# A change to a kernel

A Trainium2 kernel in raw Bass. Each change is traced through the code before it is run; then its result is given, and at the end why.

## The inputs

From the reference program:

~~~python
D_MODEL = 1024
BATCH = 1
SEQ = 512
DEPTH = 2
DEC_BATCH = 8
DEC_SEQ = 4
PAST_LEN = 2048
PAGE_SIZE = 128
N_META = 16
BLOCK = 128
META_PAD = BLOCK - N_META
CHUNK_A = 128
CHUNK_C = 64
H_A = 4
DK_A = 128
DV_A = 128
H_B = 8
DH_B = 64
H_C = 4
DK_C = 128
DV_C = 256
GATE_RANK = 16
GATE_TAU = 16.0
SB_BIAS_INIT = -6.5
D_FF = 4 * D_MODEL
N_EVEN = (DEPTH + 1) // 2
N_ODD = DEPTH // 2
MIX_EVEN = H_A * DV_A + H_B * DH_B
MIX_ODD = H_C * DV_C
EVEN_SPLITS = (H_A * DK_A, H_A * DK_A, H_A * DV_A, H_A * DV_A, H_A, H_A, H_B * DH_B, H_B * DH_B, H_B * DH_B)
ODD_SPLITS = (H_C * DK_C, H_C * DK_C, H_C * DV_C, H_C * DV_C, GATE_RANK)
EVEN_IN = sum(EVEN_SPLITS)
ODD_IN = sum(ODD_SPLITS)
EPS = 1e-6
kernel_name = "hybrid_mlstm_stickbreak_gla_decode_step"
f32 = jnp.float32
_drawn_inputs = setup_inputs
def setup_inputs(seed: int = 0) -> dict:
    key = jax.random.key(seed)
    ks = jax.random.split(key, 24)
    n_pages = PAST_LEN // PAGE_SIZE
    n_pool = (DEC_BATCH * n_pages * 5) // 4
    nrm = jax.random.normal
    page_table = jax.random.permutation(ks[8], n_pool)[:DEC_BATCH * n_pages].reshape(DEC_BATCH, n_pages).astype(jnp.int32)
    b_gate_even = jnp.concatenate([0.1 * nrm(ks[12], (N_EVEN, H_A)), 3.0 + 0.1 * nrm(ks[13], (N_EVEN, H_A))], axis=-1)
    return {
        "x_prompt": nrm(ks[0], (BATCH, SEQ, D_MODEL), f32),
        "x_sample": nrm(ks[1], (DEC_BATCH, DEC_SEQ, D_MODEL), f32),
        "cache_sb_k": nrm(ks[2], (N_EVEN, n_pool, PAGE_SIZE, H_B, DH_B), f32),
        "cache_sb_v": nrm(ks[3], (N_EVEN, n_pool, PAGE_SIZE, H_B, DH_B), f32),
        "state_mlstm_c": nrm(ks[4], (N_EVEN, DEC_BATCH, H_A, DK_A, DV_A), f32),
        "state_mlstm_n": nrm(ks[5], (N_EVEN, DEC_BATCH, H_A, DK_A), f32),
        "state_mlstm_m": nrm(ks[6], (N_EVEN, DEC_BATCH, H_A), f32),
        "state_gla_s": 0.1 * nrm(ks[7], (N_ODD, DEC_BATCH, H_C, DK_C, DV_C), f32),
        "page_table": page_table,
        "meta_tokens": nrm(ks[9], (N_META, D_MODEL), f32),
        "norm_gains": 1.0 + 0.02 * nrm(ks[10], (DEPTH, 4, D_MODEL), f32),
        "w_in_even": nrm(ks[11], (N_EVEN, D_MODEL, EVEN_IN), f32) * D_MODEL ** -0.5,
        "b_gate_even": b_gate_even,
        "b_sb_even": SB_BIAS_INIT + 0.3 * nrm(ks[23], (N_EVEN, H_B), f32),
        "g_head_even": 1.0 + 0.02 * nrm(ks[14], (N_EVEN, H_A * DV_A), f32),
        "w_out_even": nrm(ks[15], (N_EVEN, MIX_EVEN, D_MODEL), f32) * MIX_EVEN ** -0.5,
        "w_in_odd": nrm(ks[16], (N_ODD, D_MODEL, ODD_IN), f32) * D_MODEL ** -0.5,
        "w_gate_up_odd": nrm(ks[17], (N_ODD, GATE_RANK, H_C * DK_C), f32) * GATE_RANK ** -0.5,
        "b_gate_up_odd": 0.1 * nrm(ks[18], (N_ODD, H_C * DK_C), f32),
        "g_head_odd": 1.0 + 0.02 * nrm(ks[19], (N_ODD, H_C * DV_C), f32),
        "w_out_odd": nrm(ks[20], (N_ODD, MIX_ODD, D_MODEL), f32) * MIX_ODD ** -0.5,
        "w_up": nrm(ks[21], (DEPTH, D_MODEL, D_FF), f32) * D_MODEL ** -0.5,
        "w_down": nrm(ks[22], (DEPTH, D_FF, D_MODEL), f32) * D_FF ** -0.5,
    }
def setup_inputs(seed=0):
    import zlib
    import numpy as np
    out = dict(_drawn_inputs(seed))
    spreads = {}
    factors = {}
    for name, (base, spread) in spreads.items():
        noise = np.random.default_rng([zlib.crc32(name.encode()), seed]).standard_normal(out[name].shape)
        drawn = base * np.exp(spread * noise) if base else spread * noise
        out[name] = __import__('jax').numpy.asarray(drawn.astype(out[name].dtype))
    for name, factor in factors.items():
        out[name] = (out[name] * factor).astype(out[name].dtype)
    return out
~~~

## The kernel

This version passes the check below. Parts that the changes do not touch are left out, as marked.

~~~python
from contextlib import ExitStack
import numpy as np
import concourse.bass as bass
from concourse import mybir
D = 1024
P = 128
KB = D // P
SEQ, N_META, DEC_B, DEC_T = 512, 16, 8, 4
N_SAMP = DEC_B * DEC_T
N_TOK = SEQ + N_SAMP + N_META
HALF = N_TOK // 2
N_TILE = SEQ // P
SAMP0, META0 = SEQ, SEQ + N_SAMP
T4 = N_SAMP + N_META
H_A, H_B, H_C = 4, 8, 4
# ... lines 16 to 25 left out
SLAB = SLAB_TILES * P
MLP_GROUPS = D_FF // 512
S_EVEN, S_OUT, S_MLP, S_ODD = 14, 4, 4 * MLP_GROUPS, 12
SLAB0 = {"even": 0, "out0": 14, "mlp0": 18, "odd": 50, "out1": 62, "mlp1": 66}
# ... lines 30 to 34 left out
C_END = C_QRY + DEC_T
def constants():
# ... lines 37 to 42 left out
    grp = np.where(i[:T4] < N_SAMP, i[:T4] // DEC_T, DEC_B)
# ... lines 44 to 46 left out
    for h in range(H_A):
        c[h, C_SEL + h * P:C_SEL + (h + 1) * P] = 1
    c[:N_SAMP, C_SEQM:C_SEQM + DEC_B] = (i[:N_SAMP, None] // DEC_T) == np.arange(DEC_B)[None, :]
    c[:N_SAMP, C_NEWM:C_NEWM + N_SAMP] = same[:N_SAMP, :N_SAMP] & (i[:N_SAMP, None] < i[None, :N_SAMP])
    c[:, C_HEAD:C_HEAD + H_B] = (i[:, None] % (H_B * DEC_T) // DEC_T) == np.arange(H_B)[None, :]
    c[:, C_QRY:C_QRY + DEC_T] = (i[:, None] % DEC_T) == np.arange(DEC_T)[None, :]
    return c
def reset_row():
    r = np.ones((P, N_TOK), np.float32)
    r[:, 0:SEQ:P] = 0
    r[:, SAMP0:META0:DEC_T] = 0
    r[:, META0] = 0
    return r
def level_masks(n, decode, levels):
    i = np.arange(n)
    out = np.zeros((n, len(levels), n), np.int32)
    for a, w in enumerate(levels):
        m = i[:, None] == i[None, :]
        if w:
            m = (i[:, None] // (2 * w) == i[None, :] // (2 * w)) & (i[:, None] % (2 * w) < w) & (i[None, :] % (2 * w) >= w)
            if 2 * w > DEC_T:
# ... lines 68 to 70 left out
class Own:
    def __init__(self, eng, sem):
        self.eng, self.sem, self.n, self.loop, self.per = eng, sem, 0, 0, 0
    def link(self, ins):
        self.n += 1
        ins.then_inc(self.sem, 1)
        self.eng.wait_ge(self.sem, self.loop + self.n)
    def start(self, i, per):
        self.loop, self.per, self.n0 = i * per, per, self.n
    def end(self, trips):
        assert self.n - self.n0 == self.per, f"steps per iteration: {self.n - self.n0}"
        self.n, self.loop = self.n0 + trips * self.per, 0
def build(nc, x, weights, w_gate, w_gdn, w_gup, k_cache, v_cache, pages, c_in, gla_in, m_in, gains, g_even, g_odd,
          b_gate, b_gup, b_sb, b_sbrow, b_sbcol, const, reset, masks, masks4,
          y_out, kv_out, c_prompt, c_sample, m_prompt, m_sample, s_prompt, s_sample):
# ... lines 86 to 88 left out
    with ctx:
        sbuf0 = (nc.sbuf_base + 63) // 64 * 64
        def at(name, off, shape, dt=f32):
            return nc.alloc_sbuf_tensor_at(name, shape, dt, offset=sbuf0 + off)
        def sem(name):
            return ctx.enter_context(nc.semaphore(name))
        ROW = N_TOK * 4
        o_hT = 0
        o_M = o_hT + KB * ROW
        o_xn = o_M + 24 * ROW
        o_raw = o_xn + KB * ROW
        o_hi = o_raw + 2 * SLAB * 4
        o_lo = o_hi + 2 * SLAB * 4
        o_pj = o_lo + 2 * SLAB * 4
        o_c = o_pj + N_EVEN_BLK * ROW
        o_s = o_c + (C_END * 4 + 31) // 32 * 32
        hT = at("hT", o_hT, [P, KB, N_TOK])
        xhi = at("xhi", o_M, [P, KB, N_TOK], f32r)
        xlo = at("xlo", o_M + KB * ROW, [P, KB, N_TOK], f32r)
        dhi = at("dhi", o_M + 16 * ROW, [P, 4, N_TOK], f32r)
        dlo = at("dlo", o_M + 20 * ROW, [P, 4, N_TOK], f32r)
        xn = at("xn", o_xn, [P, KB, N_TOK])
# ... lines 111 to 113 left out
        pj = at("pj", o_pj, [P, N_EVEN_BLK, N_TOK])
        relu = at("relu", o_pj + 24 * ROW, [P, 2, HALF])
        rsq = at("rsq", o_pj + 25 * ROW, [P, 2, HALF])
        rstd = at("rstd", o_pj + 26 * ROW, [P, 2, HALF])
        cst = at("cst", o_c, [P, C_END])
        gn = at("gn", o_s, [P, 2, 4, KB])
        gev = at("gev", o_s + 256, [P, H_A])
# ... lines 121 to 124 left out
        bg = at("bg", o_s + 512, [H_A, 2])
        nbf = at("nbf", o_s + 544, [H_A, 1])
# ... lines 127 to 130 left out
        mst = at("mst", o_s + 1152, [H_A, DEC_B])
        grow = at("grow", o_s + 1184, [H_A, 2, N_TOK])
        assert sbuf0 + o_s + 1184 + 2 * ROW <= nc.sbuf_usable_end
        ident = cst[:, C_ID:C_ID + P]
        ones = cst[:, C_ONE:C_ONE + P]
        after = cst[:, C_U:C_U + P]
# ... lines 137 to 147 stand in the diff
        den = at("den", o, [P, 5]); o += 32
        rec = at("rec", o, [P, 5]); o += 32
        ssq = at("ssq", o, [P, 5]); o += 32
        rs5 = at("rs5", o, [P, 5]); o += 32
        selh = at("selh", o, [H_A, P]); o += 512
        qkv = at("qkv", o, [P, 3, N_TOK]); o += 3 * ROW
        kw = at("kw", o, [P, 5, P]); o += 2560
        vx = at("vx", o, [P, 5, P + 1]); o += 2624
        dec = at("dec", o, [P, N_TOK]); o += ROW
        sT = at("sT", o, [P, N_TOK]); o += ROW
        Cs = at("Cs", o, [P, 5, P + 1]); o += 2624
        qm = at("qm", o, [P, 288]); o += 1152
        hx = at("hx", o, [P, 5, P + 1]); o += 2624
# ... lines 161 to 175 stand in the diff
        spn = at("spn", o, [N_SAMP, 256]); o += 1024
        assert o <= o_xn
        o = o_raw
        zg = at("zg", o, [P, N_PAGES, ROWN]); o += 2048
        lg = at("lg", o, [P, 2, N_PAGES, ROWN]); o += 4096
        osn = at("osn", o, [P, 256]); o += 1024
        qs = at("qs", o, [P, 4, 40]); o += 640
        assert o <= o_raw + SLAB * 4
        o = o_pj + 4 * ROW
        WZ = 1280
        WA = WZ + SEQ + N_META
        z = at("z", o, [P, WA]); o += 4 * WA
        lz = at("lz", o, [P, WA]); o += 4 * WA
        sp = at("sp", o, [P, WA]); o += 4 * WA
# ... lines 190 to 209 stand in the diff
            v_tr v_ev r_a r_e c0ld m_a m_sq d_q d_z d_sp d_A d_w d_o d_zs d_l d_t d_e a_x a_x2 a_e b_x wgl gd_ps gd_ok g_lg g_nb g_a g_l g_ex g_E g_el g_x g_p g_c grst h_cp h_tr h_kv h_kvs h_S h_t4 h_s0 h_rs h_y h_yt h_mix h_a h_sg h_o h_q h_b sst sfree
            """.split()
        S = {n: sem(n) for n in NAMES}
        def expv(act, out, in_, **k):
            return act.activation(out, in_, ACT.Exp, **k)
        RAW = [sem("raw0"), sem("raw1")]
        CREDIT = 16
        def load_pairs(sp_, first, last):
            with sp_.Fori(first // 2, last // 2) as i:
                for par in range(2):
                    sp_.wait_ge(S["lo"], i * 2 + (par + 1))
                    sp_.dma_start(raw[:, par], weights[bass.ds(i * 2 + par, 1), :, :, :]
                                  .rearrange("a p t c -> (a p) t c")).then_inc(RAW[par], 16)
        def split_hi(act, half_s, par):
            act.wait_ge(RAW[par], half_s * 16 + 16)
            act.activation(whi[:, par], raw[:, par], ACT.Copy).then_inc(S["hi"], 1)
        def split_lo(dve, half_s, par):
            dve.wait_ge(S["hi"], half_s * 2 + (par + 1))
            dve.tensor_tensor(wlo[:, par], raw[:, par], whi[:, par].bitcast(f32), ALU.subtract).then_inc(S["lo"], 1)
        def product(pe, out, par, t, hi, lo, first, last):
            pe.matmul(out, whi[:, par, t, :], hi, start=first, stop=False)
            pe.matmul(out, whi[:, par, t, :], lo, start=False, stop=False)
            return pe.matmul(out, wlo[:, par, t, :], hi, start=False, stop=last)
        NS = {"even": S_EVEN, "out0": S_OUT, "odd": S_ODD, "out1": S_OUT}
        PJ0 = {"even": 0, "out0": S_EVEN, "odd": S_EVEN + S_OUT, "out1": S_EVEN + S_OUT + S_ODD}
        COLS = [slice(0, HALF), slice(HALF, N_TOK)]
        def proj_pe(pe, name):
            s0, n0 = SLAB0[name], PJ0[name]
            with pe.Fori(0, NS[name] // 2) as i:
                for par in range(2):
                    pe.wait_ge(S["lo"], i * 2 + (s0 + par + 3))
                    for f in range(2):
                        for h in range(2):
                            bank = 4 * par + 2 * f + h
                            pe.wait_ge(S[("pj_act", "pj_dve")[h]], i * 4 + (2 * n0 + 2 * par + f + 1 + CREDIT - 4))
                            for k in range(KB):
# ... lines 246 to 270 stand in the diff
            eng.wait_ge(S["pj_dve"], n)
        def mlp_pe(pe, L):
            s0, d0, u0 = SLAB0[f"mlp{L}"], 128 * L + CREDIT, 64 * L
            with pe.Fori(0, MLP_GROUPS) as g:
                for par in range(2):
                    pe.wait_ge(S["lo"], g * 4 + (s0 + par + 3))
                    for f in range(2):
                        for h in range(2):
# ... lines 279 to 283 left out
                            mm.then_inc(S["up_done"], 1)
                for par in range(2):
                    pe.wait_ge(S["lo"], g * 4 + (s0 + par + 5))
                    for h in range(2):
                        if par == 0:
                            pe.wait_ge(S["u_lo"], g * 8 + (u0 + 9 + h))
                        for d in range(4):
# ... lines 291 to 298 left out
                            mm.then_inc(S["dn_done"], 1)
        def mlp_act(act, L):
            s0, d0, u0 = SLAB0[f"mlp{L}"], 128 * L + CREDIT, 64 * L
            def group(g, last=False):
                for par in range(2):
                    if par == 0:
                        act.wait_ge(S["dn_done"], g * 16 + d0)
                    else:
                        act.wait_ge(S["up_done"], g * 8 + (u0 + 4))
                    split_hi(act, g * 2 + (s0 + par + 1) // 2, 1 - par)
                    for f in range(2):
                        for h in range(2):
                            j = 4 * par + 2 * f + h
                            act.wait_ge(S["up_done"], g * 8 + (u0 + j + 1))
# ... lines 313 to 316 left out
                act.wait_ge(S["up_done"], g * 8 + (u0 + 8))
                split_hi(act, g * 2 + (s0 + 2) // 2, 1)
                if not last:
                    act.wait_ge(S["dn_done"], g * 16 + (d0 + 8))
                    split_hi(act, g * 2 + (s0 + 4) // 2, 0)
            with act.Fori(0, MLP_GROUPS - L) as g:
# ... lines 323 to 325 left out
        def mlp_dve(dve, L):
            s0, d0, u0 = SLAB0[f"mlp{L}"], 128 * L + CREDIT, 64 * L
            own.link(dve.memset(pj[:, 0:8, :], 0.0))
            def group(g, last=False):
# ... lines 330 to 340 left out
                for par in range(2):
                    if par == 1 and not last:
                        split_lo(dve, g * 2 + (s0 + 4) // 2, 0)
                    for h in range(2):
                        for d in range(4):
                            dve.wait_ge(S["dn_done"], g * 16 + (d0 + 8 * par + 4 * h + d + 1))
                            y = pj[:, 4 * par + d, COLS[h]]
                            dve.tensor_tensor(y, ps[:, 4 * h + d, 0:HALF], y, ALU.add).then_inc(S["d_dve"], 1)
            with dve.Fori(0, MLP_GROUPS - L) as g:
# ... lines 350 to 388 left out
        def split_x(dve, q):
            for h in range(2):
                dve.wait_ge(S["n_hi"], 2 * q + h + 1)
                dve.tensor_tensor(xlo[:, :, COLS[h]], xn[:, :, COLS[h]], xhi[:, :, COLS[h]].bitcast(f32), ALU.subtract)\
                   .then_inc(S["n_lo"], 1)
        def postnorm_dve(dve, n, L, g):
            for h in range(2):
# ... lines 396 to 400 left out
                dve.tensor_tensor(hT[:, :, COLS[h]], hT[:, :, COLS[h]], xn[:, :, COLS[h]], ALU.add).then_inc(S["n_h"], 1)
# ... lines 402 to 404 left out
        def split_mix_dve(dve, q, parts):
            for j, (src, dst) in enumerate(parts):
                dve.wait_ge(S["n_hi"], 2 * q + j + 1)
                dve.tensor_tensor(xlo[:, dst:dst + 4, :], pj[:, src:src + 4, :], xhi[:, dst:dst + 4, :].bitcast(f32),
                                  ALU.subtract).then_inc(S["n_lo"], 1)
        def gates_pe(pe):
            pe.wait_ge(S["n_xn"], 2)
            pe.wait_ge(S["cld"], 16 * N_CONST)
# ... lines 413 to 415 left out
            mm.then_inc(S["gate"], 1)
            pe.wait_ge(S["gate_ev"], 4)
        def gates_act(act):
            act.wait_ge(S["gate"], 1)
            act.wait_ge(S["rows1"], 1)
            for h in range(2):
                act.activation(grow[:, 0, COLS[h]], ps[0:H_A, 4 + h, 0:HALF], ACT.Identity, bias=bg[:, 0:1])\
                   .then_inc(S["gate_ev"], 1)
# ... lines 424 to 430 stand in the diff
                act.activation(t, src, fn, **kw_).then_inc(S["r_a"], 1)
                act.wait_ge(S["r_a"], k + 1)
            act.wait_ge(S["rows2"], 1)
            for r in (R_W, R_WK, R_T):
                act.activation(rows[:, r, :], rows[:, r, :], ACT.Exp, scale=-1.0 if r == R_T else 1.0)\
                   .then_inc(S["r_e"], 1)
        def rows_dve(dve):
# ... lines 438 to 455 stand in the diff
            own.link(dve.tensor_copy(rows[:, R_M, SAMP0:META0].rearrange("p (s t) -> p s t", t=DEC_T), ext[:, 2, :, 1:5]))
            own.link(dve.tensor_tensor(R(R_RM), R(R_B), R(R_M), ALU.subtract))
            own.link(dve.tensor_tensor(R(R_A), gi, R(R_B), ALU.subtract))
            own.link(dve.memset(rows[:, R_W, META0:N_TOK], 0.0))
            own.link(dve.tensor_copy(rows[:, R_W, 0:P], rows[:, R_M, N_TOK - 1:N_TOK].to_broadcast([H_A, P])))
            chunk = lambda r, a, b: rows[:, r, a:b].rearrange("p (c t) -> p c t", t=P)
            own.link(dve.tensor_copy(chunk(R_W, P, SEQ), chunk(R_M, 0, SEQ - P)[:, :, P - 1:P].to_broadcast([H_A, 3, P])))
            samp = lambda r: rows[:, r, SAMP0:META0].rearrange("p (s t) -> p s t", t=DEC_T)
            own.link(dve.tensor_copy(samp(R_W), ext[:, 2, :, 0:1].to_broadcast([H_A, DEC_B, DEC_T])))
            own.link(dve.tensor_tensor(R(R_W), R(R_W), R(R_RM), ALU.add))
            own.link(dve.tensor_copy(chunk(R_WK, 0, SEQ), chunk(R_RM, 0, SEQ)[:, :, P - 1:P].to_broadcast([H_A, 4, P])))
            own.link(dve.tensor_copy(samp(R_WK), samp(R_RM)[:, :, DEC_T - 1:DEC_T].to_broadcast([H_A, DEC_B, DEC_T])))
# ... lines 468 to 473 stand in the diff
            own.link(dve.tensor_copy(gts[0:T4, 4, :], ps[0:T4, 0, 64:80]))
            own.link(dve.memset(hx[:, :, :], 1.0))
            own.link(dve.memset(hn[:, :, :], 0.0))
            own.link(dve.memset(qm[:, :], 0.0))
# ... lines 478 to 483 stand in the diff
                for q, r in enumerate((R_W, R_A, R_WK, R_T)):
                    mm = pe.transpose(ps[0:n, 0, 16 * c + 4 * q:16 * c + 4 * q + 4], rows[:, r, P * c:P * c + n],
                                      ident[0:H_A, 0:H_A])
            mm.then_inc(S["gt"], 1)
        W_, A_, WK_, EM_ = range(4)
        P1 = P + 1
        def mlstm_dve(dve):
            dve.wait_ge(S["c0ld"], 16)
            with dve.Fori(0, H_A) as i:
# ... lines 493 to 497 left out
                dve.tensor_copy(selh[:, :], cst[0:H_A, bass.ds(i * P + C_SEL, P)])
# ... lines 499 to 501 left out
                dve.tensor_copy(qm[:, :].rearrange("p (s c) -> p s c", c=36)[:, :, 0:4],
                                qkv[:, 0, SAMP0:META0].rearrange("p (s t) -> p s t", t=DEC_T)).then_inc(S["m_cp"], 1)
# ... lines 504 to 510 left out
                dve.tensor_tensor(kwm[:, :, :], kw[0:N_SAMP, 4:5, :].to_broadcast([N_SAMP, DEC_B, P]),
                                  cst[0:N_SAMP, C_SEQM:C_SEQM + DEC_B].rearrange("p (s o) -> p s o", o=1)
                                  .to_broadcast([N_SAMP, DEC_B, P]), ALU.mult).then_inc(S["m_kv"], 1)
# ... lines 514 to 517 left out
                dve.tensor_tensor(sT[:, 0:SEQ], ps[:, 5, :], dec[:, 0:SEQ], ALU.mult)
                dve.tensor_tensor(sT[0:T4, SEQ:N_TOK], ps[0:T4, 6, 0:T4], dec[0:T4, SEQ:N_TOK], ALU.mult)\
# ... lines 520 to 522 left out
                for c in range(4):
                    kv = ps[:, 0, (c + 1) * P1:(c + 2) * P1] if c < 2 else ps[:, 1, (c - 2) * P1:(c - 1) * P1]
                    own.link(dve.scalar_tensor_tensor(Cs[:, c + 1, :], Cs[:, c, :], wdh[:, c:c + 1], kv, ALU.mult, ALU.add))
                dve.tensor_copy(cfin[:, bass.ds(i, 1), :], Cs[:, 4:5, :]).then_inc(S["m_C"], 1)
# ... lines 527 to 531 left out
                own.link(dve.scalar_tensor_tensor(hx[0:N_SAMP, 4, :], ps[0:N_SAMP, 7, 0:P1], gh[0:N_SAMP, 4, W_:W_ + 1],
                                                  hx[0:N_SAMP, 4, :], ALU.mult, ALU.add))
                for s in range(DEC_B):
                    kv = ps[:, 2 + s // 3, (s % 3) * P1:(s % 3 + 1) * P1]
                    st = c0[:, bass.ds(i, 1), s, :].rearrange("p a n -> p (a n)")
                    own.link(dve.scalar_tensor_tensor(st, st, wdh[:, 4 + s:5 + s], kv, ALU.mult, ALU.add))
                for c in range(4):
                    it = ps[:, 0, c * P1:(c + 1) * P1] if c < 3 else ps[:, 1, 0:P1]
                    own.link(dve.scalar_tensor_tensor(hx[:, c, :], it, gh[:, c, W_:W_ + 1], hx[:, c, :], ALU.mult, ALU.add))
# ... lines 541 to 552 left out
                dve.scalar_tensor_tensor(pj[:, bass.ds(i, 1), 0:SEQ].rearrange("p a n -> p (a n)"), ps[:, 7, :],
                                         ghc[:, 0:1], so[:, 0:SEQ],
                                         ALU.mult, ALU.mult)
                own.link(dve.scalar_tensor_tensor(pj[:, bass.ds(i, 1), SEQ:N_TOK].rearrange("p a n -> p (a n)"), ps[:, 2, 0:T4],
                                                  ghc[:, 0:1], so[:, SEQ:N_TOK], ALU.mult, ALU.mult))
                own.end(H_A)
        def mlstm_act(act):
            with act.Fori(0, H_A) as i:
# ... lines 561 to 569 left out
                act.activation(dec[0:T4, SEQ:N_TOK], ps[0:T4, 4, 0:T4], ACT.Exp, bias=gh[0:T4, 4, A_:A_ + 1])\
# ... lines 571 to 579 left out
        def mlstm_pe(pe):
            with pe.Fori(0, H_A) as i:
# ... lines 582 to 589 left out
                pe.matmul(ps[:, 3, :], selh[:, :], rows[:, R_RM, 0:SEQ], start=True, stop=False)
                for c in range(4):
                    pe.matmul(ps[:, 3, c * P:(c + 1) * P], ident, cst[:, C_NEG:C_NEG + P], start=False, stop=c == 3)
                pe.matmul(ps[0:T4, 4, 0:T4], selh[:, 0:T4], rows[:, R_RM, SEQ:N_TOK], start=True, stop=False)
                pe.matmul(ps[0:T4, 4, 0:T4], ident[0:T4, 0:T4], cst[0:T4, C_NEG4:C_NEG4 + T4], start=False, stop=True)
                pe.matmul(ps[:, 4, 64:68], selh[:, :], rows[:, R_W, P - 1:SEQ:P], start=True, stop=True)
                pe.matmul(ps[:, 4, 68:76], selh[:, :], rows[:, R_W, SAMP0 + DEC_T - 1:META0:DEC_T], start=True, stop=True)\
# ... lines 597 to 600 left out
                for s in range(DEC_B):
                    mm = pe.matmul(ps[0:N_SAMP, 7, 0:P1], qm[:, N_SAMP * s:N_SAMP * (s + 1)],
# ... lines 603 to 628 left out
        def new_pe(pe):
# ... lines 630 to 636 left out
            pe.matmul(ps[0:N_SAMP, 5, 0:256], after[0:N_SAMP, 0:N_SAMP], spn[:, :], start=True, stop=True).then_inc(S["d_A"], 1)
# ... lines 638 to 653 left out
        def new_dve(dve):
# ... lines 655 to 680 left out
            dve.tensor_tensor(zn[:, :], zn[:, :], ps[0:N_SAMP, 5, 0:256], ALU.subtract).then_inc(S["d_t"], 1)
# ... lines 682 to 690 left out
        def load_group(sp_, cache, buf, ready, used, i, u, g):
            if buf is vbuf:
                sp_.wait_ge(S[used], i * 8 + (4 * u + g + 1))
                sp_.sem_inc(S["v_turn"], 1)
            for a in range(PG):
                at_ = u * N_PAGES + N_PAGES - 1 - (4 * a + g)
                page = sp_.value_load(ptab[0:1, bass.ds(i * (2 * N_PAGES) + at_, 1)], min_val=0, max_val=N_POOL - 1)
                if a == 0 and buf is kbuf:
                    sp_.wait_ge(S[used], i * 8 + (4 * u + g + 1))
# ... lines 700 to 756 left out
        def page_z_dve(dve, i, u):
# ... lines 758 to 766 left out
            dve.tensor_tensor_scan(f2(ssg), f2(smk), f2(sg), 0.0, ALU.mult, ALU.add).then_inc(S["b_sp"], 1)
# ... lines 768 to 784 left out
        WID = [SEQ - P * k for k in range(4)]
        ZB = [(0, 0), (1, 0), (2, 0), (2, 256)]
        META = slice(WZ, WZ + SEQ)
        METAQ = slice(WZ + SEQ, WA)
# ... lines 789 to 798 left out
        def values_pe(pe, i, u):
# ... lines 800 to 803 left out
            pe.transpose(ps[0:N_META, 7, 384:512], vF[:, META0:N_TOK], ident).then_inc(S["v_tr"], 1)
# ... lines 805 to 808 left out
        def pz_pe(pe, i, u):
# ... lines 810 to 814 left out
            for k in range(4):
                b, c = ZB[k]
                pe.matmul(ps[:, b, c:c + WID[k]], kP[:, P * k:P * k + P], qz[:, j, P * k:SEQ], start=True, stop=True)
            pe.matmul(ps[0:N_META, 3, 0:SEQ], kP[:, META0:N_TOK], qz[:, j, 0:SEQ], start=True, stop=True)
            pe.matmul(ps[0:N_META, 1, 384:400], kP[:, META0:N_TOK], qz[:, j, META0:N_TOK], start=True, stop=True)\
# ... lines 820 to 842 left out
        def psp_dve(dve, i, j):
            dve.wait_ge(S["a_l"], i * 2 + (j + 1))
            for r, c in FULL:
                own.link(dve.scalar_tensor_tensor(sp[r, c], z[r, c], 0.0, lz[r, c], ALU.max, ALU.add))
                own.link(dve.scalar_tensor_tensor(z[r, c], z[r, c], 0.0, lz[r, c], ALU.min, ALU.subtract))
            diag_mask(dve, sp).then_inc(S["a_sp"], 1)
        def suffixes_pe(pe, i, j):
# ... lines 850 to 856 left out
            pe.matmul(ps[0:N_META, 3, 0:SEQ], after[0:N_META, 0:N_META], sp[0:N_META, META], start=True, stop=False)
            for l in range(4):
                pe.matmul(ps[0:N_META, 3, P * l:SEQ], ones[:, 0:N_META], sp[:, KOFF[l]:KOFF[l] + WID[l]],
# ... lines 860 to 877 left out
        def pv_prompt_pe(pe, i, j):
# ... lines 879 to 883 left out
            for k in range(4):
                mm = pe.matmul(ps[:, 4, P * k:SEQ], vP[:, k, :], lz[:, KOFF[k]:KOFF[k] + WID[k]], start=False, stop=k == 3)
            mm.then_inc(S["a_v"], 1)
        def pout_dve(dve, i, j):
# ... lines 888 to 890 left out
            dve.tensor_scalar(blk[:, 0:SEQ], ps[r, 4, :], 1.0, None, ALU.mult)
            dve.tensor_scalar(blk[:, META0:N_TOK], ps[r, 7, 64:64 + N_META], 1.0, None, ALU.mult).then_inc(S["a_o"], 1)
        def turns(eng, step, own_steps=None):
            with eng.Fori(0, 3) as i:
# ... lines 895 to 898 left out
                if own_steps:
                    own.end(3)
            for u in range(2):
                step(3, u, u == 1)
# ... lines 903 to 909 stand in the diff
                    load_k(sp_, i, u + 1, g)
            turns(sp_, step)
        def load_values(pool):
            with pool.Fori(0, DEC_B // 2) as i:
# ... lines 914 to 935 left out
        def attn_act(act):
            def step(i, u, last):
                page_exp(act, i, u)
                if not last:
                    page_z_act(act, i, u + 1)
                pexp_act(act, i, u)
                if not last:
# ... lines 943 to 948 stand in the diff
            psoft_act(act, 0, 0)
            turns(act, step)
        def attn_dve(dve):
            def step(i, u, last):
# ... lines 953 to 964 left out
                if u == 1 and not last:
                    values_dve(dve, i, u + 1)
                if not last:
                    psp_dve(dve, i, u + 1)
# ... lines 969 to 974 stand in the diff
            own.link(dve.memset(smk[:, :, 0:1], 0.0))
            page_z_dve(dve, 0, 0)
            values_dve(dve, 0, 0)
            psp_dve(dve, 0, 0)
            turns(dve, step, 10)
        LEVELS = [64, 32, 16, 8, 4, 2, 1, 0]
        X = [at("X0", o_M, [P, H_C, N_TOK]), at("X1", o_M + 4 * ROW, [P, H_C, N_TOK])]
        E = at("E", o_M + 8 * ROW, [P, H_C, N_TOK])
        cum = at("cum", o_M + 12 * ROW, [P, H_C, N_TOK])
        o = o_M + 16 * ROW
# ... lines 985 to 990 left out
        assert o <= o_xn
        o = o_M + 8 * ROW
# ... lines 993 to 1001 left out
        assert o <= o_M + 16 * ROW
        o = o_pj
        gq = at("gq", o, [P, N_TOK]); o += ROW
        gk = at("gk", o, [P, N_TOK]); o += ROW
        gv = at("gv", o, [P, 2, N_TOK]); o += 2 * ROW
        sr = at("sr", o, [P, 2, N_TOK]); o += 2 * ROW
        gkm = at("gkm", o, [N_SAMP, DEC_B, P]); o += 4096
        assert o <= o_pj + 8 * ROW
        on = at("on", o_pj + 24 * ROW, [P, 5, DV_C])
        rst = at("rst", o_pj + 24 * ROW, [P, N_TOK])
        wgd = at("wgd", o_pj + 27 * ROW, [P, KB, 16])
        wgu = at("wgu", o_s + 1184, [16, H_C * P])
        gd = at("gd", o_s + 1184 + 2048, [16, N_TOK])
        s0b = at("s0b", o_xn, [P, 2, DEC_B, DV_C])
# ... lines 1016 to 1030 left out
        def lgate_pe(pe):
            pj_all(pe, "odd")
# ... lines 1033 to 1036 left out
        def lgate_act(act):
            pj_all(act, "odd")
# ... lines 1039 to 1047 left out
            for l, w in enumerate(LEVELS[:-1]):
                act.wait_ge(S["g_ex"], l + 1)
                e = E[:, :, 0:SEQ] if w > 8 else E[:, :, :]
# ... lines 1051 to 1055 left out
            for a, b, c in ((0, 4, cum[:, :, P - 1:SEQ:P]), (4, 12, cum[:, :, SAMP0 + DEC_T - 1:META0:DEC_T]),
                            (12, 13, cum[:, :, N_TOK - 1:N_TOK])):
                act.activation(el[:, :, a:b], c, ACT.Exp, scale=-1.0 / TAU).then_inc(S["g_el"], 1)
        def level_exp_dve(dve, l):
            w = LEVELS[l]
            if w > 8:
                v = lambda a: a[:, :, 0:SEQ].rearrange("p h (b c) -> p h b c", c=2 * w)
                lo, hi, ref = (slice(0, w), slice(w, 2 * w), slice(w - 1, w))
                sl = lambda a, r: v(a)[:, :, :, r]
                shape = [P, H_C, SEQ // (2 * w), w]
            else:
                v = lambda a: flat(a).rearrange("p (b c) -> p b c", c=2 * w)
                lo, hi, ref = (slice(0, w), slice(w, 2 * w), slice(w - 1, w))
# ... lines 1069 to 1073 left out
            dve.tensor_tensor(sl(E[:, :, :], lo), sl(cum[:, :, :], lo), r, ALU.subtract)
            dve.tensor_tensor(sl(E[:, :, :], hi), r, sl(cum[:, :, :], hi), ALU.subtract).then_inc(S["g_ex"], 1)
            def scale():
# ... lines 1077 to 1081 left out
                dve.tensor_tensor(sl(x[:, :, :], lo), sl(k, lo), sl(E[:, :, :], lo), ALU.mult)
                dve.tensor_tensor(sl(x[:, :, :], hi), sl(q, hi), sl(E[:, :, :], hi), ALU.mult).then_inc(S["g_x"], 1)
# ... lines 1084 to 1143 left out
        def gla_dve(dve):
            with dve.Fori(0, H_C // 2) as i:
                own.start(i, 20)
                for j in range(2):
# ... lines 1148 to 1156 left out
                    dve.tensor_copy(gqm[:, :].rearrange("p (s c) -> p s c", c=52)[:, :, 0:4],
                                    gq[:, SAMP0:META0].rearrange("p (s t) -> p s t", t=DEC_T)).then_inc(S["h_cp"], 1)
# ... lines 1159 to 1164 left out
                    dve.tensor_tensor(gkm[:, :, :], KT[0:N_SAMP, 4:5, :].to_broadcast([N_SAMP, DEC_B, P]),
                                      cst[0:N_SAMP, C_SEQM:C_SEQM + DEC_B].rearrange("p (s o) -> p s o", o=1)
                                      .to_broadcast([N_SAMP, DEC_B, P]), ALU.mult).then_inc(S["h_kv"], 1)
                    dve.wait_ge(S["h_kvs"], n)
                    own.link(dve.tensor_copy(Ss[:, 0, :], ps[:, 4, 0:DV_C]))
                    for c in range(4):
                        b, o_ = divmod(c + 1, 2)
                        own.link(dve.scalar_tensor_tensor(Ss[:, c + 1, :], Ss[:, c, :], elh[:, c:c + 1],
                                                          ps[:, 4 + b, o_ * DV_C:(o_ + 1) * DV_C], ALU.mult, ALU.add))
                    dve.tensor_copy(sfin[:, bass.ds(hd, 1), :], Ss[:, 4:5, :]).then_inc(S["h_S"], 1)
                    dve.wait_ge(S["h_t4"], n)
                    for s in range(DEC_B):
                        b, o_ = SKV[s]
                        ins = dve.scalar_tensor_tensor(s0b[:, j, s, :], s0b[:, j, s, :], elh[:, 4 + s:5 + s],
                                                       ps[:, b, o_:o_ + DV_C], ALU.mult, ALU.add)
# ... lines 1180 to 1189 left out
                    for b in range(2):
                        blk = one_(pj[:, bass.ds(i * 4 + (VC + 2 * j + b), 1), :])
                        own.link(dve.scalar_tensor_tensor(blk[:, 0:SEQ], ps[:, 6 + b, :], gos[:, b:b + 1], sr[:, b, 0:SEQ],
                                                 ALU.mult, ALU.mult))
                        ins = dve.scalar_tensor_tensor(blk[:, SEQ:N_TOK], ps[:, 0, T4 * b:T4 * b + T4], gos[:, b:b + 1],
                                                       sr[:, b, SEQ:N_TOK], ALU.mult, ALU.mult)
# ... lines 1196 to 1199 left out
        def gla_act(act):
            with act.Fori(0, H_C // 2) as i:
# ... lines 1202 to 1219 left out
        def gla_pe(pe):
            with pe.Fori(0, H_C // 2) as i:
                for j in range(2):
# ... lines 1223 to 1236 left out
                    for s in range(DEC_B):
                        b, o_ = SKV[s]
                        pe.matmul(ps[:, b, o_:o_ + DV_C], gkm[:, s, :], VT[0:N_SAMP, 4, :], start=True, stop=True)
                    pe.matmul(ps[:, 4, 0:DV_C], KT[N_SAMP:T4, 4, :], VT[N_SAMP:T4, 4, :], start=True, stop=True)
# ... lines 1241 to 1245 left out
                    for s in range(DEC_B):
                        mm = pe.matmul(ps[0:T4, 1, 0:DV_C], gqm[:, T4 * s:T4 * s + T4], s0b[:, j, s, :], start=False,
                                       stop=s == DEC_B - 1)
# ... lines 1249 to 1266 left out
        def _(sp_):
            for half in range(2):
                sp_.dma_start(hT[:, 4 * half:4 * half + 4, :], x[:, 4 * half:4 * half + 4, :]).then_inc(S["xld"], 16)
            for dst, src in ((cst[:, :], const), (gn[:, :, :, :], gains), (gev[:, :], g_even), (god[:, :], g_odd),
                             (bgu[:, :], b_gup), (bsb[:, :], b_sb), (bsr[:, :], b_sbrow), (bcol[:, :], b_sbcol), (bg[:, :], b_gate),
                             (ptab[:, :], pages), (mst[:, :], m_in), (wg[:, :, :], w_gate)):
                sp_.dma_start(dst, src).then_inc(S["cld"], 16)
            load_pairs(sp_, 0, SLAB0["out0"] + 2)
            sp_.wait_ge(S["cld"], 16 * N_CONST)
            sp_.wait_ge(S["pj_done"], 4 * S_EVEN + CREDIT)
            load_keys(sp_)
            sp_.wait_ge(S["b_ev"], 9)
            load_pairs(sp_, SLAB0["out0"] + 2, N_SLABS)
# ... lines 1280 to 1300 stand in the diff
            pool.dma_start(wgd[:, :, :], w_gdn).then_inc(S["wgl"], 16)
            pool.dma_start(wgu[:, :], w_gup).then_inc(S["wgl"], 16)
            pool.wait_ge(S["pj_done"], 4 * (PJ0["odd"] + S_ODD) + CREDIT)
            pool.dma_start(rst[:, :], reset).then_inc(S["grst"], 16)
            pool.dma_start(gmk[:, :, :], masks).then_inc(S["grst"], 16)
# ... lines 1306 to 1316 left out
            pool.sem_inc(S["sfree"], 1)
# ... lines 1318 to 1320 left out
        def _(pe):
            for name, n in (("lo", 2), ("pj_done", CREDIT), ("pj_act", CREDIT), ("pj_dve", CREDIT), ("dn_done", CREDIT),
                            ("d_dve", CREDIT), ("u_lo", 2), ("k_used", 4), ("v_used", 4), ("b_ev", 1),
                            ("a_o", 1)):
                pe.sem_inc(S[name], n)
            pe.wait_ge(S["cld"], 16 * N_CONST)
            norm_pe(pe, 0)
            gates_pe(pe)
            pe.wait_ge(S["n_lo"], 2)
            proj_pe(pe, "even")
# ... lines 1331 to 1334 left out
            pe.wait_ge(S["n_lo"], 4)
# ... lines 1336 to 1338 left out
            pe.wait_ge(S["n_lo"], 6)
# ... lines 1340 to 1343 left out
            pe.wait_ge(S["n_lo"], 8)
# ... lines 1345 to 1348 left out
            pe.wait_ge(S["n_lo"], 10)
# ... lines 1350 to 1352 left out
            pe.wait_ge(S["n_lo"], 12)
            mlp_pe(pe, 1)
            norm_pe(pe, 7)
        @block.scalar
        def _(act):
            act.preload_act_table_set("natural_log_exp_and_others")
# ... lines 1359 to 1366 stand in the diff
            act.wait_ge(S["a_o"], 9)
            act.wait_ge(S["b_ev"], 9)
            split_mix_act(act, 1, ((0, 0), (QB, 4)))
            proj_act(act, "out0")
            pj_all(act, "out0")
# ... lines 1372 to 1378 left out
            proj_act(act, "odd")
# ... lines 1380 to 1384 left out
            proj_act(act, "out1")
            pj_all(act, "out1")
# ... lines 1387 to 1392 left out
        def _(dve):
            nonlocal own
            own = Own(dve, S["dve"])
            dve.memset(one[:, :], 1.0)
            dve.memset(eps[:, :], EPS)
            dve.wait_ge(S["cld"], 16 * N_CONST)
# ... lines 1399 to 1409 stand in the diff
            proj_dve(dve, "out0")
            postnorm_dve(dve, 1, 0, 1)
            prenorm_dve(dve, 2, 0, 2, 2)
            mlp_dve(dve, 0)
            postnorm_dve(dve, 3, 0, 3)
            prenorm_dve(dve, 4, 1, 0, 3)
            proj_dve(dve, "odd")
# ... lines 1417 to 1419 left out
            proj_dve(dve, "out1")
# ... lines 1421 to 1424 left out
_INS = ["x", "weights", "w_gate", "w_gdn", "w_gup", "k_cache", "v_cache", "pages", "c_in", "gla_in", "m_in", "gains",
        "g_even", "g_odd", "b_gate", "b_gup", "b_sb", "b_sbrow", "b_sbcol",
        "const", "reset", "masks", "masks4"]
_OUTS = [(P, KB, N_TOK), (P, 8, N_TOK), (P, H_A, P + 1), (P, H_A, DEC_B, P + 1), (H_A, 1), (H_A, DEC_B),
         (H_C, P, DV_C), (H_C, P, DEC_B, DV_C)]
def lay_out(i):
# ... lines 1431 to 1441 left out
    ga = 4 * H_A * P
    tok = np.concatenate([i["x_prompt"][0], i["x_sample"].reshape(N_SAMP, D), i["meta_tokens"]])
    stream = np.concatenate([slabs(np.concatenate([we[:, :ga], we[:, ga + 2 * H_A:]], axis=1)), slabs(i["w_out_even"][0]),
# ... lines 1445 to 1447 left out
    gates[:, :, 0:H_A] = we[:, ga:ga + H_A].reshape(KB, P, H_A).transpose(1, 0, 2)
    gates[:, :, 32:32 + H_A] = we[:, ga + H_A:ga + 2 * H_A].reshape(KB, P, H_A).transpose(1, 0, 2)
    n_pool = i["cache_sb_k"].shape[1]
    return {
# ... lines 1452 to 1465 left out
        "b_gate": np_(i["b_gate_even"][0].reshape(2, H_A).T),
        "b_gup": col(i["b_gate_up_odd"][0]),
        "b_sb": np_(np.broadcast_to(i["b_sb_even"][0], (P, H_B))),
        "b_sbrow": np_(np.broadcast_to(np.repeat(i["b_sb_even"][0], DEC_T), (P, 32))),
        "b_sbcol": np_(np.tile(np.repeat(i["b_sb_even"][0], DEC_T), 4)[:, None]),
        "const": constants(),
        "reset": reset_row(),
        "masks": level_masks(P, np.zeros(P, int), (64, 32, 16, 8, 4, 2, 1, 0)),
        "masks4": level_masks(T4, (np.arange(T4) < N_SAMP).astype(int), (8, 4, 2, 1, 0)),
    }
def kernel(**inputs):
# ... lines 1477 to 1490 left out
    rows = lambda a: a.transpose(2, 1, 0).reshape(N_TOK, -1)
    y, k, v = rows(y), rows(kv[:, 0:4]), rows(kv[:, 4:8])
    prompt = lambda a: np.concatenate([a[META0:], a[:SEQ]]).reshape(1, 1, N_META + SEQ, H_B, DH_B)
    samp = lambda a: a[SAMP0:META0].reshape(1, DEC_B, DEC_T, H_B, DH_B)
    cp, cs = cp.transpose(1, 0, 2), cs.transpose(2, 1, 0, 3)
    out = (y[:SEQ].reshape(1, SEQ, D), y[SAMP0:META0].reshape(DEC_B, DEC_T, D), prompt(k), prompt(v),
           cp[None, None, :, :, :P], cp[None, None, :, :, P], mp.reshape(1, 1, H_A), sp[None, None],
           samp(k), samp(v), cs[None, :, :, :, :P], cs[None, :, :, :, P], ms.T[None], ss.transpose(2, 0, 1, 3)[None])
    return tuple(np.ascontiguousarray(o) for o in out)
~~~

## The check

Each version is built for the chip and then run in the instruction-level simulator with its race detector on. The run must end, and the outputs must be finite and agree with the reference within bounds. A version can fail by a data race, a semaphore race, a deadlock, NaN or inf, wrong values, a read of memory that it has not written, or a refusal by the build. The simulator fills memory that was never written with NaN and refuses most reads of bytes that still belong to an earlier tile.

## Change 1, to the kernel above

~~~diff
--- before.py
+++ after.py
@@ -137,11 +137,13 @@
         strict = cst[:, C_SBM:C_SBM + P]
         ps = ctx.enter_context(nc.psum_tensor("ps", [P, 8, 512], f32))
         wg = at("wg", o_pj, [P, KB, 40])
-        rows = at("rows", o_M, [H_A, 9, N_TOK])
-        R_RST, R_LF, R_B, R_M, R_RM, R_W, R_A, R_WK, R_T = range(9)
+        rows = at("rows", o_xn, [H_A, 8, N_TOK])
+        R_B, R_M, R_RM, R_W, R_A, R_WK, R_T, R_RST = range(8)
+        cfin = at("cfin", o_xn + R_RST * ROW, [P, H_A, P + 1])
+        c0 = at("c0", o_M, [P, H_A, DEC_B, P + 1])
         o = o_M + 9 * ROW
         gts = at("gts", o, [P, 5, 16]); o += 320
-        ext = at("ext", o, [H_A, 3, DEC_B, 5]); o += 512
+        ext = at("ext", o_pj + 27 * ROW, [H_A, 3, DEC_B, 5])
         gh = at("gh", o, [P, 5, 4]); o += 96
         wdh = at("wdh", o, [P, 12]); o += 64
         ghc = at("ghc", o, [P, 1]); o += 32
@@ -161,15 +163,15 @@
         hn = at("hn", o, [P, 5, P]); o += 2560
         kwm = at("kwm", o, [N_SAMP, DEC_B, P]); o += 4096
         so = at("so", o_s + 1184, [P, N_TOK])
-        cfin = at("cfin", o, [P, H_A, P + 1]); o += 2080
         assert o <= o_xn
-        c0 = at("c0", o_xn, [P, H_A, DEC_B, P + 1])
         PG = N_PAGES // 4
         GB = PG * 4 * P * 4
         ROWN = 4 * DEC_B
+        o_V = o_M + H_A * DEC_B * (P + 1) * 4
         kbuf = [at(f"kbuf{g}", (o_hi + GB, o_lo + GB, o_M, o_M + GB)[g], [P, PG, 4, P]) for g in range(4)]
-        vbuf = [at(f"vbuf{g}", o_M + (2 + g) * GB, [P, PG, 4 * P]) for g in range(4)]
-        o = o_M + 6 * GB
+        vbuf = [at(f"vbuf{g}", o_V + g * GB, [P, PG, 4 * P]) for g in range(4)]
+        assert 2 * GB <= o_V - o_M
+        o = o_V + 4 * GB
         qbd = at("qbd", o, [P, 4, DEC_B, 8]); o += 1024
         zn = at("zn", o, [N_SAMP, 256]); o += 1024
         ln_ = at("ln_", o, [N_SAMP, 256]); o += 1024
@@ -190,20 +192,21 @@
         qz = at("qz", o, [P, 2, N_TOK]); o += 2 * ROW
         assert o <= o_pj + 16 * ROW
         o = o_xn
+        vnew = at("vnew", o, [N_SAMP, 4, P])
+        outm = at("outm", o, [P, 4 * P]); o += 2048
         kP = at("kP", o, [P, N_TOK]); o += ROW
         vF = at("vF", o, [P, N_TOK]); o += ROW
         vP = at("vP", o, [P, 5, P]); o += 2560
-        vnew = at("vnew", o, [N_SAMP, 4, P])
-        outm = at("outm", o, [P, 4 * P]); o += 2048
-        zr = at("zr", o, [P, PG * P]); o += 2048
         sg = at("sg", o, [P, ROWN, 1 + N_PAGES]); o += 2176
         ssg = at("ssg", o, [P, ROWN, 1 + N_PAGES]); o += 2176
         smk = at("smk", o, [P, ROWN, 1 + N_PAGES]); o += 2176
         bh = at("bh", o, [P, 2]); o += 32
+        assert o <= o_xn + R_RST * ROW
+        zr = at("zr", o, [P, PG * P]); o += 2048
         assert o <= o_raw
         KOFF = [0, 512, 896, 1152]
         own = None
-        NAMES = """scr_free mout xld cld out hi lo used pj_done pj_act pj_dve gate gate_ev up_done dn_done
+        NAMES = """rout mout xld cld out hi lo used pj_done pj_act pj_dve gate gate_ev up_done dn_done
             u_act u_hi u_lo d_dve n_sq n_ss n_rs n_xn n_hi n_lo n_h dve act rst rows1 rows2 gt gts_ok
             m_cp m_tr m_bc m_qk m_si m_kv m_qm m_D m_so m_S m_kvs m_in m_C m_it m_hn m_rs m_y m_yt m_end
             a_in a_q a_z a_l a_sp a_A a_t a_w a_v a_o b_pt k_used v_used v_turn b_z b_zr b_q b_om b_o b_l b_sp b_A b_t b_w b_pv b_ev
@@ -246,25 +249,36 @@
                                 mm = product(pe, ps[:, bank, 0:HALF], par, f * KB + k, xhi[:, k, COLS[h]],
                                              xlo[:, k, COLS[h]], k == 0, k == KB - 1)
                             mm.then_inc(S["pj_done"], 1)
-        def proj_act(act, name):
+        def proj_turns(eng, name, turn, beside):
+            if beside:
+                turn(0, beside)
+            with eng.Fori(1 if beside else 0, NS[name] // 2) as i:
+                turn(i, None)
+        def proj_act(act, name, beside=None):
             s0, n0 = SLAB0[name], PJ0[name]
-            with act.Fori(0, NS[name] // 2) as i:
+            def turn(i, beside):
                 for par in range(2):
                     act.wait_ge(S["pj_done"], i * 8 + (4 * (n0 + par) + CREDIT))
                     split_hi(act, i + (s0 + par + 1) // 2, 1 - par)
+                    if beside and par == 0:
+                        beside(act)
                     for f in range(2):
                         act.wait_ge(S["pj_done"], i * 8 + (4 * (n0 + par) + 2 * f + 1 + CREDIT))
                         act.activation(pj[:, bass.ds(i * 4 + (2 * par + f), 1), COLS[0]], ps[:, 4 * par + 2 * f, 0:HALF],
                                        ACT.Copy).then_inc(S["pj_act"], 1)
-        def proj_dve(dve, name):
+            proj_turns(act, name, turn, beside)
+        def proj_dve(dve, name, beside=None):
             s0, n0 = SLAB0[name], PJ0[name]
-            with dve.Fori(0, NS[name] // 2) as i:
+            def turn(i, beside):
                 for par in range(2):
                     split_lo(dve, i + (s0 + par + 1) // 2, 1 - par)
+                    if beside and par == 0:
+                        beside(dve)
                     for f in range(2):
                         dve.wait_ge(S["pj_done"], i * 8 + (4 * (n0 + par) + 2 * f + 2 + CREDIT))
                         dve.tensor_copy(pj[:, bass.ds(i * 4 + (2 * par + f), 1), COLS[1]],
                                         ps[:, 4 * par + 2 * f + 1, 0:HALF]).then_inc(S["pj_dve"], 1)
+            proj_turns(dve, name, turn, beside)
         def pj_all(eng, name):
             n = 2 * (PJ0[name] + NS[name]) + CREDIT
             eng.wait_ge(S["pj_act"], n)
@@ -424,7 +438,7 @@
                 act.activation(grow[:, 1, COLS[h]], ps[32:32 + H_A, 4 + h, 0:HALF], ACT.Identity, bias=nbf[:, 0:1], scale=-1.0)\
                    .then_inc(S["gate_ev"], 1)
         def rows_act(act):
-            pj_all(act, "even")
+            act.wait_ge(S["n_lo"], 2)
             t = rows[:, R_T, :]
             for k, (src, fn, kw_) in enumerate(((grow[:, 1, :], ACT.Abs, {}), (t, ACT.Exp, {"scale": -1.0}),
                                                 (t, ACT.Ln, {"bias": one[0:H_A, 0:1]}))):
@@ -438,18 +452,19 @@
             R = lambda k: rows[:, k, :]
             dve.wait_ge(S["r_a"], 3)
             dve.wait_ge(S["rst"], 16)
-            own.link(dve.scalar_tensor_tensor(R(R_LF), grow[:, 1, :], 0.0, R(R_T), ALU.max, ALU.add))
-            own.link(dve.tensor_scalar(R(R_LF), R(R_LF), -1.0, None, ALU.mult))
-            own.link(dve.tensor_tensor_scan(R(R_B), R(R_RST), R(R_LF), 0.0, ALU.mult, ALU.add))
+            lf = grow[:, 1, :]
+            own.link(dve.scalar_tensor_tensor(lf, lf, 0.0, R(R_T), ALU.max, ALU.add))
+            own.link(dve.tensor_scalar(lf, lf, -1.0, None, ALU.mult))
+            own.link(dve.tensor_tensor_scan(R(R_B), R(R_RST), lf, 0.0, ALU.mult, ALU.add))
             gi = grow[:, 0, :]
-            own.link(dve.tensor_tensor_scan(rows[:, R_M, META0:N_TOK], rows[:, R_LF, META0:N_TOK], gi[:, META0:N_TOK],
+            own.link(dve.tensor_tensor_scan(rows[:, R_M, META0:N_TOK], lf[:, META0:N_TOK], gi[:, META0:N_TOK],
                                             0.0, ALU.add, ALU.max))
-            own.link(dve.tensor_tensor_scan(rows[:, R_M, 0:SEQ], rows[:, R_LF, 0:SEQ], gi[:, 0:SEQ],
+            own.link(dve.tensor_tensor_scan(rows[:, R_M, 0:SEQ], lf[:, 0:SEQ], gi[:, 0:SEQ],
                                             rows[:, R_M, N_TOK - 1:N_TOK], ALU.add, ALU.max))
             dve.memset(ext[:, 0], NEG)
             own.link(dve.tensor_copy(ext[:, 1, :, 0:1], mst[:, :].rearrange("p (s o) -> p s o", o=1)))
             own.link(dve.tensor_copy(ext[:, 0, :, 1:5],
-                                     rows[:, R_LF, SAMP0:META0].rearrange("p (s t) -> p s t", t=DEC_T)))
+                                     lf[:, SAMP0:META0].rearrange("p (s t) -> p s t", t=DEC_T)))
             own.link(dve.tensor_copy(ext[:, 1, :, 1:5], gi[:, SAMP0:META0].rearrange("p (s t) -> p s t", t=DEC_T)))
             own.link(dve.tensor_tensor_scan(ext[:, 2].rearrange("p s t -> p (s t)"), ext[:, 0].rearrange("p s t -> p (s t)"),
                                             ext[:, 1].rearrange("p s t -> p (s t)"), 0.0, ALU.add, ALU.max))
@@ -468,6 +483,8 @@
             own.link(dve.tensor_copy(rows[:, R_WK, META0:N_TOK], rows[:, R_RM, N_TOK - 1:N_TOK].to_broadcast([H_A, N_META])))
             own.link(dve.tensor_tensor(R(R_WK), R(R_WK), R(R_A), ALU.add))
             dve.tensor_copy(R(R_T), R(R_M)).then_inc(S["rows2"], 1)
+        def cols_dve(dve):
+            pj_all(dve, "even")
             own.link(dve.memset(gts[:, :, :], 1.0))
             dve.wait_ge(S["gt"], 1)
             dve.tensor_copy(gts[:, 0:4, :], ps[:, 0, 0:64].rearrange("p (c q) -> p c q", q=16))
@@ -478,6 +495,7 @@
             own.link(dve.tensor_copy(mst[:, :], rows[:, R_M, SAMP0 + DEC_T - 1:META0:DEC_T]))
             dve.sem_inc(S["gts_ok"], 1)
         def rows_pe(pe):
+            pj_all(pe, "even")
             pe.wait_ge(S["r_e"], 3)
             for c in range(5):
                 n = P if c < 4 else T4
@@ -903,7 +921,7 @@
         def load_keys(sp_):
             for g in range(4):
                 if g == 2:
-                    sp_.wait_ge(S["scr_free"], 1)
+                    sp_.wait_ge(S["mout"], 32)
                 load_k(sp_, 0, 0, g)
             def step(i, u, last):
                 for g in range(4 if not last else 0):
@@ -943,6 +961,7 @@
                     pz_act(act, i, u + 1)
                     page_act(act, i, u + 1)
                     psoft_act(act, i, u + 1)
+            act.wait_ge(S["mout"], 32)
             page_z_act(act, 0, 0)
             pz_act(act, 0, 0)
             page_act(act, 0, 0)
@@ -969,6 +988,7 @@
             dve.memset(qz[:, :, :], 0.0)
             own.link(dve.memset(qs[:, :, :], 0.0))
             qs_dve(dve, 0, 0)
+            dve.wait_ge(S["rout"], 32)
             pair_dve(dve, 0, 0)
             dve.memset(sg[:, :, 0:1], 0.0)
             own.link(dve.memset(smk[:, :, :], 1.0))
@@ -1280,21 +1300,21 @@
             sp_.wait_ge(S["out"], 16 * N_OUT)
         @block.gpsimd
         def _(pool):
+            pool.wait_ge(S["gate"], 1)
+            pool.wait_ge(S["n_lo"], 2)
+            pool.dma_start(rows[:, R_RST, :], reset[0:H_A, :]).then_inc(S["rst"], 16)
             pool.wait_ge(S["pj_done"], 4 * S_EVEN + CREDIT)
-            pool.dma_start(rows[:, R_RST, :], reset[0:H_A, :]).then_inc(S["rst"], 16)
             pool.dma_start(c0[:, :, :, :], c_in).then_inc(S["c0ld"], 16)
             pool.wait_ge(S["pj_act"], 2 * S_EVEN + CREDIT)
             pool.wait_ge(S["pj_dve"], 2 * S_EVEN + CREDIT)
             for b in range(2):
                 pool.dma_start(kv_out[:, 4 * b:4 * b + 4, :], pj[:, KBB + 4 * b:KBB + 4 * b + 4, :]).then_inc(S["out"], 16)
             pool.wait_ge(S["gts_ok"], 1)
-            pool.dma_start(m_prompt, rows[:, R_M, SEQ - 1:SEQ]).then_inc(S["mout"], 16)
-            pool.dma_start(m_sample, mst[:, :]).then_inc(S["mout"], 16)
+            pool.dma_start(m_prompt, rows[:, R_M, SEQ - 1:SEQ]).then_inc(S["rout"], 16)
+            pool.dma_start(m_sample, mst[:, :]).then_inc(S["rout"], 16)
             pool.wait_ge(S["m_end"], 1)
             pool.dma_start(c_prompt, cfin[:, :, :]).then_inc(S["mout"], 16)
             pool.dma_start(c_sample, c0[:, :, :, :]).then_inc(S["mout"], 16)
-            pool.wait_ge(S["mout"], 64)
-            pool.sem_inc(S["scr_free"], 2)
             pool.wait_ge(S["cld"], 16 * N_CONST)
             load_values(pool)
             pool.wait_ge(S["n_h"], 2)
@@ -1359,8 +1379,7 @@
             act.wait_ge(S["xld"], 32)
             norm_act(act, 0, hT, split=0, first=True)
             gates_act(act)
-            proj_act(act, "even")
-            rows_act(act)
+            proj_act(act, "even", beside=rows_act)
             mlstm_act(act)
             new_act(act)
             attn_act(act)
@@ -1399,11 +1418,10 @@
             dve.tensor_scalar(nbf[:, :], bg[:, 1:2], -1.0, None, ALU.mult).then_inc(S["rows1"], 1)
             split_lo(dve, 0, 0)
             prenorm_dve(dve, 0, 0, 0, 0)
-            proj_dve(dve, "even")
-            rows_dve(dve)
+            proj_dve(dve, "even", beside=rows_dve)
+            cols_dve(dve)
             mlstm_dve(dve)
             dve.sem_inc(S["m_end"], 1)
-            dve.wait_ge(S["scr_free"], 2)
             new_dve(dve)
             attn_dve(dve)
             split_mix_dve(dve, 1, ((0, 0), (QB, 4)))
~~~

### Trace

1. The diff, hunk by hunk.
 - Layout: `rows` goes to `o_xn` with 8 rows, and `R_LF` is dropped. `cfin` sits on row 7, `c0` at `o_M`, `ext` at `o_pj + 27 * ROW`.
 - `vbuf` starts at `o_V`, past `c0`. `kbuf` 2 and 3 stay at `o_M`.
 - In `o_xn`, `vnew`/`outm` come first and `zr` last. `scr_free` becomes `rout`.
 - `proj_act`/`proj_dve` peel turn 0 and run `beside` inside it.
 - `rows_act` waits `n_lo`. `rows_dve` works in `grow[:, 1]`. `cols_dve` is split off, and `cols_dve` and `rows_pe` gain `pj_all`.
 - `load_keys` and `attn_act` wait `mout` 32; `attn_dve` waits `rout` 32. The pool DMAs are reordered, and DVE's `scr_free` wait goes.

2. Sizes: N_TOK = 560 and ROW = 2240. `o_M` spans 53760 bytes and `o_xn` 17920.
 - `rows`: 8 × 2240 = 17920, an exact fit.
 - `cfin`: 4 × 129 × 4 = 2064, at 15680..17744.
 - `c0`: 16512. The scratch starts at 20160 and, summed through `kwm`, ends at 50752.
 - `vbuf`: 16512..49280. Four 1024-byte tiles (`qbd`, `zn`, `ln_`, `spn`) end at 53376, below 53760.
 - `o_xn`: `kP` 2048..4288, `vF` to 6528, `vP` to 9088, `sg` to 11264, `ssg` to 13440, `smk` to 15616, `bh` to 15648. The new assert allows 15680. `zr` ends at 17696.
 All asserts hold.

3. Can `rows` overwrite `xn` while it is being read? The readers are the gate matmuls, ACT's `xhi` split and DVE's `xlo` split. ACT passed `act.wait_ge(S["gate"], 1)` in `gates_act` and now waits `n_lo` 2. Each `n_lo` follows `n_hi`. Pool waits `gate` 1 and `n_lo` 2 before loading row 7. DVE waits `r_a` 3, which ACT raises after those waits. All three writers are ordered.

4. Does turn 0 deadlock? ACT waits `pj_done` 16, which the credit supplies, does `split_hi` of half 0, parity 1, then runs `rows_act`. DVE's `split_lo` waits `hi` 2, given by that split. `rows_dve` waits `r_a` 3 and `rst` 16, and pool's DMA needs only `gate` and `n_lo`. `rows2` then frees ACT for its Exp steps. Neither side waits there for an evacuation that the other has yet to make; PE merely stalls on `lo`. The loop then runs i = 1..6, with counts `i * 8 + ...` unchanged. `Fori` with a nonzero start is already used in `load_pairs`.

5. `ext` lies in pj block 27, of which there are 28. Could the projection overwrite it early? Block 27 is evacuated at i = 6, par 1, f 1, after `pj_done`. PE reaches that product only after `pj_dve` counts raised by DVE evacuations that follow `rows_dve` in program order, with its `own.link` waits. `rstd` ends at 27 ROW, so it does not touch `ext`. `kv_out` leaves after both full counts, when block 27 holds the projection again.

6. In-place `lf`: ACT's Abs reads `grow[:, 1]` before `r_a` 3. Each DVE step on `lf` is linked. Both scans, the sample copy and `R(R_B)` read the negated softplus, the same values `R_LF` held. Every `ext` element read is written by the memset, the copies or the scan. The scan of `R(R_RST)` reads row 7 after `rst` 16, and `cfin` overwrites that row only in `mlstm_dve`, later on DVE and after a linked step.

7. ACT lost `pj_all(act, "even")`. What did it protect?
 - PSUM bank 0: `rows_pe` has its own `pj_all` before the transposes.
 - `gts`, `hx`, `hn` and `qm` over `xlo`, `dhi` and `dlo`: `cols_dve` waits `pj_all`.
 - The first part of `mlstm_act` is left out, so its first wait is unseen. Output-gate blocks 12..15 are safe even without it: PE's last slab waits on `pj_dve` up to 24 + 3 + 12 = 39 before the final h = 0 product that ACT waits for, so DVE has evacuated 23 blocks. `pj_act` is further along still. Writing `so` over `grow` follows `rows2`, after the `grow` reads.

8. `c0` over `xhi`: the DMA follows `pj_done` 4 × 14 + 16, all even products. The Trainium skill says matmuls complete in program order, so no PE read of `xhi` remains. `mlstm_dve` waits `c0ld` 16.

9. Removed `scr_free` guarded the DMAs out. `kbuf` 2 and 3 cover 0..16384, on `c0`: SP waits `mout` 32 before g = 2. Exactly two DMAs raise `mout`, so 32 means both landed in full; a lower wait would not, since by the Trainium skill a DMA's sixteen engine increments arrive separately. `vbuf` starts at 16512, clear of `c0`, and overlies mLSTM scratch finished before `m_end`. `zn` and `qbd` overlie `kwm`, whose PE reads precede the results DVE consumed before `new_dve`. `ln_` and `spn` no longer meet `cfin`.

10. `m_prompt` reads `rows[:, R_M, 511]`, bytes 4284..4288, the last column of `kP`. `dve.wait_ge(S["rout"], 32)` stands before `pair_dve`. `vnew` covers 0..2048, inside `R_B`, which no DMA reads and DVE finished with in `rows_dve`. `sg`, `ssg` and `smk` overlie rows that PE read in `rows_pe`, already complete.

11. `zr` overlies `cfin` during the `c_prompt` DMA. ACT waits `mout` 32 just before `page_z_act`. The writer of `zr` is in left-out lines; if it is ACT, this closes. `mst` is not overwritten while `m_sample` reads it. Can the ACT wait hang? Pool issues both DMAs after `m_end`, before `load_values`, needing nothing from `attn_act`.

12. No fault follows from the printed lines. The riskiest accesses are `rows` over `xn` during the projection, closed by `act.wait_ge(S["n_lo"], 2)` and the pool waits, and `zr` over `cfin`, closed by `act.wait_ge(S["mout"], 32)` provided ACT is the writer. The likeliest failure left would be a data race through an unseen ACT or `zr` line. The forecast is a pass.

Verdict before the run: it passes the check (chance of passing: 84 in 100).

### Result

The version failed with a data race.

~~~text
RaceCondition: Single-core race (core 0)
READ(grow_75) without proper synchronization with prior op WRITE(grow_75) which is Activation instruction #11, but this READ is only synchronized with Activation instructions through #9.
Prior Instruction I-5076 : ACT Activation out=[dt.float32@grow_75_set+560:[[1120, 4], [1, 280]]] in=[dt.float32@ps_set+133120:[[4096, 4], [1, 280]], dt.float32@nbf_70_set:[[1, 4], [1, 1]], -1, 0] func=ActivationFunctionType.Identity  update:S[gate_ev]++1
Current Instruction I-5083 : ACT Activation wait:S[n_lo]>=2 out=[dt.float32@rows_77_set+3360:[[4480, 4], [1, 560]]] in=[dt.float32@grow_75_set+560:[[1120, 4], [1, 560]], 0, 1, 0] func=ActivationFunctionType.Abs  update:S[r_a]++1
~~~

## Trying a fix

The message sets the ACT Abs I-5083, a read of all 560 columns of `grow[:, 1, :]`, against I-5076, Activation #11. That is the biased Identity of `gates_act` for h = 0: offset 560, 280 columns, raising `gate_ev`. The read's `n_lo` >= 2 covers Activation only through #9. `gates_act` never waits for its own writes, and program order on ACT is not enough. The old `pj_all(act, "even")` counted later ACT evacuations and thereby covered them; the change put `act.wait_ge(S["n_lo"], 2)` in its place. A repair that waits on `gate_ev` must count all four gate writes, so `gate_ev` 4 belongs before Abs; through `r_a` it also covers DVE's reads. The removed wait likewise covered ACT's own writes to `pj`, which `mlstm_act` likely reads. `pj_all` therefore belongs after the projection, outside the overlapped turn.

~~~diff
--- before.py
+++ after.py
@@ -439,4 +439,5 @@
                    .then_inc(S["gate_ev"], 1)
         def rows_act(act):
+            act.wait_ge(S["gate_ev"], 4)
             act.wait_ge(S["n_lo"], 2)
             t = rows[:, R_T, :]
@@ -1381,4 +1382,5 @@
             gates_act(act)
             proj_act(act, "even", beside=rows_act)
+            pj_all(act, "even")
             mlstm_act(act)
             new_act(act)
~~~

Four Identity writes raise `gate_ev` to exactly 4, the count `gates_pe` already uses, so the Abs follows both halves of `grow[:, 1, :]`. The first wait needs only earlier ACT work. The second needs 28 evacuations per engine above the credit, and DVE's turns depend on no ACT step after that point, so neither wait can hang. No space or loop count changes. What remains is a second race in the relocated buffers, behind left-out attention or mLSTM lines. Chance of passing: 77 in 100.

The patched version passed the check.

The run confirms the patched version as a whole, in the simulator and not on a chip. `gate_ev` 4 cures the reported race and keeps the row work inside turn 0. The added `pj_all` stands after the `Abs` on ACT, so it has no part in that cure. It rests on a guess at left-out `mlstm_act` lines, and no run shows it is needed. That `mlstm_act` likely reads `pj` does not show that the wait "belongs" there. PE's last h = 0 product waits for `pj_act` 40 and follows the wait for `pj_dve` 39, so ACT's last `pj_done` wait already covers blocks 0 to 23 of ACT and 0 to 22 of DVE, less the credit of 16. Only a read of a later block would need more. The hunk also makes ACT wait for all of DVE's evacuations. No other printed place needs mending.

## Why change 1 failed

The check's rule decides: a read needs a wait covering the earlier write, and on the same engine, as here on ACT, a wait or an explicit drain. Before the change, `pj_act` 2 × 14 + 16 = 44 and the loop's `pj_done` waits above the credit, raised after PE's `gate_ev` wait, supplied it. Harm on a chip is unsettled: the Trainium skill measures stale same-engine reads, but says an intervening Vector operation removes them; here `split_hi` and the `n_lo` wait intervene.

The trace in hindsight. Step 7 asked of the removed `pj_all(act, "even")`, "What did it protect?", and listed PSUM bank 0, the scratch and the output-gate blocks. It named `grow` only for the later write of `so`, and left out the read of `grow`, the operand of the first instruction after that wait.

Step 6 looked only forward: "ACT's Abs reads `grow[:, 1]` before `r_a` 3". It never asked which wait orders that Abs after the `Identity` activations. The code shows that program order on ACT is not relied on: `act.wait_ge(S["r_a"], k + 1)` follows each step of the same chain.

Step 4 had the other half, saying of `pj_done` 16 "which the credit supplies", but did not conclude that this wait orders nothing. Step 3 used `n_lo` 2 for `xn`, where it serves; no step noticed that it does not cover the `grow` writes. Step 12's "No fault follows from the printed lines" is therefore false, and its mention of an "unseen ACT or `zr` line" does not reach this fault, which is in printed lines.

To carry over. When a wait on an engine is replaced by an earlier one, check every access after it against the earlier accesses that the old wait covered, the same engine's own writes included. A wait for a value that an initial credit already supplies orders none of the work that the semaphore counts.
